# A change to a kernel

A Trainium2 kernel in Tile for eight cores. Each change is traced through the code before it is run; then its result is given, and at the end why.

## The inputs

From the reference program:

~~~python
D_MODEL = 1024
BATCH = 1
SEQ = 512
DEPTH = 1
HEAD_DIM = 64
N_FOX_HEADS = 8
N_DIL_HEADS = 8
FOX_WIDTH = N_FOX_HEADS * HEAD_DIM
DIL_WIDTH = N_DIL_HEADS * HEAD_DIM
MIX_WIDTH = FOX_WIDTH + DIL_WIDTH
IN_WIDTH = 3 * FOX_WIDTH + N_FOX_HEADS + 3 * DIL_WIDTH
DILATION_PATTERNS = ((128, 1), (512, 4), (2048, 16))
Q_BLOCK = 128
RMS_EPS = 1e-6
NEG_INF = -1e30
PEER_HEADS = 8
PEER_NKEYS = 128
PEER_EXPERTS = PEER_NKEYS * PEER_NKEYS
PEER_TOPK = 16
PEER_QDIM = 256
PEER_HALF = PEER_QDIM // 2
PEER_CHUNK = 128
kernel_name = "hybrid_fox_dilated_peer_block"
_drawn_inputs = setup_float32
def setup_float32(seed: int = 0) -> dict:
    key = jax.random.key(0)
    ks = jax.random.split(key, 14)
    f32 = jnp.float32
    sd = D_MODEL ** -0.5
    x = jax.random.normal(ks[0], (BATCH, SEQ, D_MODEL), f32)
    norm1_g = 1.0 + 0.05 * jax.random.normal(ks[1], (DEPTH, D_MODEL), f32)
    w_in = jnp.concatenate([
        sd * jax.random.normal(ks[2], (DEPTH, D_MODEL, 3 * FOX_WIDTH), f32),
        0.1 * sd * jax.random.normal(ks[3], (DEPTH, D_MODEL, N_FOX_HEADS), f32),
        sd * jax.random.normal(ks[4], (DEPTH, D_MODEL, 3 * DIL_WIDTH), f32),
    ], axis=-1)
    b_forget = 3.0 + 0.1 * jax.random.normal(ks[5], (DEPTH, N_FOX_HEADS), f32)
    w_out = MIX_WIDTH ** -0.5 * jax.random.normal(ks[6], (DEPTH, MIX_WIDTH, D_MODEL), f32)
    norm2_g = 1.0 + 0.05 * jax.random.normal(ks[7], (DEPTH, D_MODEL), f32)
    peer_wq = sd * jax.random.normal(ks[8], (DEPTH, D_MODEL, PEER_HEADS * PEER_QDIM), f32)
    peer_subkeys = PEER_HALF ** -0.5 * jax.random.normal(ks[9], (DEPTH, PEER_HEADS, 2, PEER_NKEYS, PEER_HALF), f32)
    peer_u = sd * jax.random.normal(ks[10], (DEPTH, PEER_EXPERTS, D_MODEL), f32)
    peer_v = (PEER_HEADS ** -0.5) * jax.random.normal(ks[11], (DEPTH, PEER_EXPERTS, D_MODEL), f32)
    normf_g = 1.0 + 0.05 * jax.random.normal(ks[12], (D_MODEL,), f32)
    return {"x": x, "norm1_g": norm1_g, "w_in": w_in, "b_forget": b_forget, "w_out": w_out,
            "norm2_g": norm2_g, "peer_wq": peer_wq, "peer_subkeys": peer_subkeys,
            "peer_u": peer_u, "peer_v": peer_v, "normf_g": normf_g}
def setup_float32(seed=0):
    import zlib
    import numpy as np
    out = dict(_drawn_inputs(seed))
    spreads = {}
    factors = {'b_forget': 23.76}
    for name, (base, spread) in spreads.items():
        noise = np.random.default_rng([zlib.crc32(name.encode()), seed]).standard_normal(out[name].shape)
        drawn = base * np.exp(spread * noise) if base else spread * noise
        out[name] = __import__('jax').numpy.asarray(drawn.astype(out[name].dtype))
    for name, factor in factors.items():
        out[name] = (out[name] * factor).astype(out[name].dtype)
    return out
def setup_inputs():
    return {k: jnp.asarray(v).astype(jnp.bfloat16) for k, v in setup_float32(0).items()}
~~~

## The kernel

This version passes the check below.

~~~python
import numpy as np
import ml_dtypes
from concourse import bass, mybir
F32 = mybir.dt.float32
BF = mybir.dt.bfloat16
U32 = mybir.dt.uint32
ALU = mybir.AluOpType
ACTF = mybir.ActivationFunctionType
AX = mybir.AxisListType
GROUPS = [list(range(8))]
ALL = ("core_a", "core_b", "hbm")
EPS = 1e-6
BIG = 1e30
def input_shard_spec():
    return {
        "b_forget": (None, ALL),
        "peer_wq": (None, None, ALL),
        "peer_subkeys": (None, ALL, None, None, None),
        "peer_u": (None, ALL, None),
        "peer_v": (None, ALL, None),
    }
def _dil_tables():
    dist = 384 + np.arange(128)[:, None] - np.arange(512)[None, :]
    mult = ((dist <= 128).astype(np.int32) + (dist % 4 == 0) + (dist % 16 == 0)) * (dist >= 0)
    out = np.empty((8, 128, 512), np.float32)
    for h in range(8):
        bias = np.log(np.maximum(mult, 1)) - 2.0 ** (-(h + 1)) * dist
        out[h] = -np.where(mult > 0, bias, -BIG)
    return out.reshape(8 * 128, 512)
def kernel(tc, ins, outs):
    nc = tc.nc
    out = outs[0]
    bf = ml_dtypes.bfloat16
    eye = np.eye(128, dtype=np.float32)
    seli = (np.arange(128)[:, None] % 16 == np.arange(128)[None, :] % 16)
    iot8 = np.tile(np.repeat(np.arange(128), 8), (128, 1))
    cbf = np.concatenate([eye, BIG * np.triu(np.ones((128, 128)), 1), seli], 1).astype(bf)
    c_iota = nc.inline_tensor(iot8.astype(bf), name="c_iota")
    c_bf = nc.inline_tensor(cbf, name="c_bf")
    cf = np.concatenate([np.triu(np.ones((128, 128))), np.ones((128, 128)), eye,
                         np.tile(np.arange(128), (128, 2)).astype(np.uint32).view(np.float32)], 1).astype(np.float32)
    c_f = nc.inline_tensor(cf, name="c_f")
    c_dil = nc.inline_tensor(_dil_tables(), name="c_dil")
    x = ins["x"][0]
    w_in = ins["w_in"][0]
    w_out = ins["w_out"][0]
    u_loc = ins["peer_u"][0]
    v_loc = ins["peer_v"][0]
    wq_loc = ins["peer_wq"][0]
    sk_loc = ins["peer_subkeys"][0, 0]
    sp = nc.sync.partition_id()
    with tc.sbuf_pool(name="const", bufs=1) as cp, tc.sbuf_pool(name="big", bufs=1) as bp, \
            tc.sbuf_pool(name="work", bufs=2) as wp, tc.sbuf_pool(name="ov", bufs=1) as ov, \
            tc.psum_pool(name="pst", bufs=2) as pst, tc.psum_pool(name="psa", bufs=4) as psa, \
            tc.psum_pool(name="psb", bufs=2) as psb:
        nc.scalar.preload_act_table_set("natural_log_exp_and_others")
        x_sb = ov.tile([128, 4, 1024], BF, name="x_sb", offset=32768)
        cbf_sb = cp.tile([128, 384], BF, name="cbf_sb")
        for t in range(4):
            nc.sync.dma_start(out=x_sb[:, t, :], in_=x[128 * t:128 * (t + 1), :])
            if t == 0:
                nc.sync.dma_start(out=cbf_sb[:], in_=c_bf[:, :])
        ident, mask_sb = cbf_sb[:, 0:128], cbf_sb[:, 128:256]
        sel_sb = cbf_sb[:, 256:384]
        grows = cp.tile([24, 128], BF, name="grows")
        nc.gpsimd.dma_start(out=grows[0:8, :], in_=ins["norm1_g"][0].rearrange("(o p) -> o p", p=128))
        nc.gpsimd.dma_start(out=grows[8:16, :], in_=ins["norm2_g"][0].rearrange("(o p) -> o p", p=128))
        nc.gpsimd.dma_start(out=grows[16:24, :], in_=ins["normf_g"].rearrange("(o p) -> o p", p=128))
        bfor = cp.tile([128, 1], BF, name="bfor")
        nc.gpsimd.dma_start(out=bfor[:], in_=ins["b_forget"][0:1, :].broadcast_to([128, 1]))
        w_sb = ov.tile([128, 8, 385], BF, name="w_sb", offset=57344)
        def load_w(i, c0, n):
            nc.sync.dma_start(out=w_sb[:, :, i:i + n],
                              in_=w_in[:, bass.ds(sp * n + c0, n)].rearrange("(o p) c -> p o c", p=128))
        load_w(128, 512, 64)
        load_w(192, 2056, 64)
        load_w(256, 1024, 64)
        load_w(320, 2568, 64)
        load_w(384, 1536, 1)
        load_w(0, 0, 64)
        load_w(64, 1544, 64)
        cf_sb = cp.tile([128, 640], F32, name="cf_sb")
        nc.sync.dma_start(out=cf_sb[:], in_=c_f[:, :])
        tri_sb, ones_sb, identf = cf_sb[:, 0:128], cf_sb[:, 128:256], cf_sb[:, 256:384]
        iotau_sb = cf_sb[:, 384:640].bitcast(U32).rearrange("p (a b) -> p a b", a=2)
        dil_sb = cp.tile([128, 512], F32, name="dil_sb")
        nc.sync.dma_start(out=dil_sb[:], in_=c_dil[bass.ds(sp * 128, 128), :])
        wo_sb = ov.tile([128, 8, 1024], BF, name="wo_sb", offset=98304)
        nc.sync.dma_start(out=wo_sb[0:64], in_=w_out[0:512, :].rearrange("(r p) d -> p r d", p=64))
        nc.sync.dma_start(out=wo_sb[64:128], in_=w_out[512:1024, :].rearrange("(r p) d -> p r d", p=64))
        xo_sb = bp.tile([64, 1024], BF, name="xo_sb")
        for t in range(4):
            nc.sync.dma_start(out=xo_sb[16 * t:16 * t + 16, :], in_=x[bass.ds(sp * 16 + 128 * t, 16), :])
        u_sb = ov.tile([128, 16, 1024], BF, name="u_sb", offset=0)
        for b in range(8):
            nc.sync.dma_start(out=u_sb[:, 2 * b:2 * b + 2, :],
                              in_=u_loc[256 * b:256 * (b + 1), :].rearrange("(i p) d -> p i d", p=128))
        wq_sb = bp.tile([128, 8, 256], BF, name="wq_sb")
        nc.sync.dma_start(out=wq_sb[:], in_=wq_loc.rearrange("(o p) c -> p o c", p=128))
        sk_sb = bp.tile([128, 2, 128], BF, name="sk_sb")
        nc.sync.dma_start(out=sk_sb[:], in_=sk_loc.rearrange("h k d -> k h d"))
        gfb = cp.tile([16, 1024], BF, name="gfb")
        nc.sync.dma_start(out=gfb[:], in_=ins["normf_g"][:].unsqueeze(0).broadcast_to([16, 1024]))
        iota_sb = cp.tile([128, 128, 8], BF, name="iota_sb")
        nc.sync.dma_start(out=iota_sb[:], in_=c_iota[:, :].rearrange("p (c t) -> p c t", t=8))
        epsc = cp.tile([128, 1], F32, name="epsc")
        nc.vector.memset(epsc[:], EPS)
        warm = cp.tile([128, 512], BF, name="warm")
        nc.vector.memset(warm[:], 0.0)
        wps = psb.tile([128, 512], F32, name="wps", tag="psb")
        for _ in range(14):
            nc.tensor.matmul(wps[:], lhsT=warm[:, 0:128], rhs=warm[:], start=True, stop=True)
        def rms_rstd(dst, ssq, n):
            nc.scalar.activation(dst, ssq, ACTF.Ln, bias=epsc[0:n, :], scale=1.0 / 1024)
            nc.scalar.activation(dst, dst, ACTF.Exp, scale=-0.5)
        ssq = cp.tile([128, 4], F32, name="ssq")
        rstd = cp.tile([128, 4], F32, name="rstd")
        xn = ov.tile([128, 4, 1024], BF, name="xn", offset=40960)
        xnT = ov.tile([128, 8, 512], BF, name="xnT", offset=49152)
        tps = [psa.tile([128, 2, 4, 128], BF, name="tp", tag="psa") for _ in range(4)]
        for t in range(4):
            junk = ov.tile([128, 1024], BF, name="junk", offset=65536 + 2048 * t)
            if t % 2 == 0:
                nc.scalar.activation(junk[:], x_sb[:, t, :], ACTF.Square, accum_out=ssq[:, t:t + 1])
            else:
                nc.vector.tensor_tensor_reduce(out=junk[:], in0=x_sb[:, t, :], in1=x_sb[:, t, :], scale=1.0, scalar=0.0,
                                               op0=ALU.mult, op1=ALU.add, accum_out=ssq[:, t:t + 1])
            rms_rstd(rstd[:, t:t + 1], ssq[:, t:t + 1], 128)
            nc.vector.tensor_scalar(out=xn[:, t, :], in0=x_sb[:, t, :], scalar1=rstd[:, t:t + 1], scalar2=None,
                                    op0=ALU.mult)
            for d in range(8):
                nc.tensor.transpose(tps[d // 2][:, d % 2, t, :], xn[:, t, 128 * d:128 * d + 128], ident)
        gps = pst.tile([128, 24], BF, name="gps", tag="pst")
        nc.tensor.transpose(gps[:], grows[:], ident[0:24, 0:24])
        gT = cp.tile([128, 24], F32, name="gT")
        nc.vector.tensor_copy(gT[:], gps[:])
        def evac_g(dst, ps, d, k):
            if k % 2:
                nc.scalar.activation(dst, ps, ACTF.Copy, scale=gT[:, d:d + 1])
            else:
                nc.vector.tensor_scalar(out=dst, in0=ps, scalar1=gT[:, d:d + 1], scalar2=None, op0=ALU.mult)
        for d in range(8):
            evac_g(xnT[:, d, :], tps[d // 2][:, d % 2].rearrange("p t c -> p (t c)"), d, d)
        qT = bp.tile([128, 512], BF, name="qT")
        kT = bp.tile([128, 512], BF, name="kT")
        def proj_qk(i, dst):
            ps = psb.tile([128, 512], F32, name="ps_qk", tag="psb")
            for d in range(8):
                nc.tensor.matmul(ps[:], lhsT=w_sb[:, d, 128 * i:128 * i + 128], rhs=xnT[:, d, :],
                                 start=(d == 0), stop=(d == 7))
            if i == 0:
                nc.scalar.activation(dst[:], ps[:], ACTF.Copy, scale=-0.125)
            else:
                nc.vector.tensor_copy(dst[:], ps[:])
        proj_qk(1, kT)
        vaug = bp.tile([128, 4, 2, 65], BF, name="vaug")
        nc.gpsimd.memset(vaug[:, :, :, 64:65], 1.0)
        zf = cp.tile([128, 4], F32, name="zf")
        for t in range(4):
            ps = psa.tile([128, 129], F32, name="ps_v", tag="psa")
            for d in range(8):
                nc.tensor.matmul(ps[:], lhsT=xnT[:, d, 128 * t:128 * t + 128], rhs=w_sb[:, d, 256:385],
                                 start=(d == 0), stop=(d == 7))
            nc.vector.tensor_scalar(out=zf[:, t:t + 1], in0=ps[:, 128:129], scalar1=bfor[:], scalar2=None,
                                    op0=ALU.add)
            nc.any.tensor_copy(vaug[:, t, :, 0:64], ps[:, 0:128].rearrange("p (a b) -> p a b", a=2))
        proj_qk(0, qT)
        az = cp.tile([128, 4], F32, name="az")
        nc.scalar.activation(az[:], zf[:], ACTF.Abs)
        nc.scalar.activation(az[:], az[:], ACTF.Exp, scale=-1.0)
        nc.scalar.activation(az[:], az[:], ACTF.Ln, bias=1.0)
        logf = cp.tile([128, 4], F32, name="logf")
        nc.vector.scalar_tensor_tensor(out=logf[:], in0=zf[:], scalar=0.0, in1=az[:], op0=ALU.min, op1=ALU.subtract)
        lpre = cp.tile([128, 4], F32, name="lpre")
        nc.vector.memset(lpre[:, 0:1], 0.0)
        for j in range(3):
            nc.vector.tensor_tensor(out=lpre[:, j + 1:j + 2], in0=lpre[:, j:j + 1], in1=logf[:, j:j + 1], op=ALU.add)
        ccol = cp.tile([128, 4], F32, name="ccol")
        cb = cp.tile([128, 512], F32, name="cb")
        def cumsum():
            cc_ps = psb.tile([128, 4], F32, name="cc_ps", tag="psb")
            nc.tensor.matmul(cc_ps[:], lhsT=tri_sb, rhs=logf[:], start=True, stop=False)
            nc.tensor.matmul(cc_ps[:], lhsT=ones_sb, rhs=lpre[:], start=False, stop=True)
            nc.vector.tensor_copy(ccol[:], cc_ps[:])
            cps = psb.tile([128, 512], F32, name="cps", tag="psb")
            for j in range(4):
                nc.tensor.matmul(cps[:, 128 * j:128 * j + 128], lhsT=ccol[:, j:j + 1].broadcast_to([128, 128]),
                                 rhs=identf, start=True, stop=True)
            nc.vector.tensor_copy(cb[:], cps[:])
        o_sb = bp.tile([128, 4, 128], BF, name="o_sb")
        def attend(qb, hd):
            W = 128 * (qb + 1)
            pr = slice(64 * hd, 64 * hd + 64)
            s_ps = psa.tile([128, 512], F32, name="s_ps", tag="psa")
            nc.tensor.matmul(s_ps[:, 0:W], lhsT=qT[pr, 128 * qb:128 * qb + 128], rhs=kT[pr, 0:W],
                             start=True, stop=(hd == 1))
            if hd == 0:
                nc.tensor.matmul(s_ps[:, W - 128:W], lhsT=ident, rhs=mask_sb, start=False, stop=True)
            s_sb = wp.tile([128, 512], F32, name="s_sb", bufs=3)
            nm = wp.tile([128, 1], F32, name="nm", bufs=4)
            bias = cb[:, 0:W] if hd == 0 else dil_sb[:, 512 - W:512]
            nc.vector.tensor_tensor_reduce(out=s_sb[:, 0:W], in0=s_ps[:, 0:W], in1=bias, scale=1.0, scalar=3e38,
                                           op0=ALU.add, op1=ALU.min, accum_out=nm[:])
            p_sb = wp.tile([128, 512], BF, name="p_sb", bufs=3)
            nc.scalar.activation(p_sb[:, 0:W], s_sb[:, 0:W], ACTF.Exp, bias=nm[:], scale=-1.0)
            pt_ps = pst.tile([128, 512], BF, name="pt_ps", tag="pst")
            for kb in range(qb + 1):
                nc.tensor.transpose(pt_ps[:, 128 * kb:128 * kb + 128], p_sb[:, 128 * kb:128 * kb + 128], ident)
            pT = wp.tile([128, 512], BF, name="pT", bufs=3)
            nc.any.tensor_copy(pT[:, 0:W], pt_ps[:, 0:W])
            o_ps = psb.tile([128, 65], F32, name="o_ps", tag="psb")
            for kb in range(qb + 1):
                nc.tensor.matmul(o_ps[:], lhsT=pT[:, 128 * kb:128 * kb + 128], rhs=vaug[:, kb, hd, :],
                                 start=(kb == 0), stop=(kb == qb))
            rz = wp.tile([128, 1], F32, name="rz", bufs=4)
            nc.vector.reciprocal(rz[:], o_ps[:, 64:65])
            nc.vector.tensor_scalar(out=o_sb[:, qb, 64 * hd:64 * hd + 64], in0=o_ps[:, 0:64], scalar1=rz[:],
                                    scalar2=None, op0=ALU.mult)
        cumsum()
        for qb, hd in [(3, 1), (2, 1), (3, 0), (1, 1), (2, 0), (0, 1), (1, 0), (0, 0)]:
            attend(qb, hd)
        mx = ov.tile([16, 8, 4, 128], BF, name="mx", offset=40960)
        with tc.collective(replica_groups=GROUPS, shared_outs=[mx[:]], sems=1, stream="e1") as cc:
            inc = cc.remote_dma_broadcast_einops(mx[:], o_sb[:], remote_sem=cc.sems[0],
                                                 rearrange="R (S p) t h -> S p R t h")
            cc.wait_inc(cc.sems[0], inc, acquire=[mx[:]])
        uT = ov.tile([128, 16, 8, 128], BF, name="uT", offset=65536)
        def u_block(i):
            up = pst.tile([128, 8, 128], BF, name="up", tag="pst")
            for d in range(8):
                last = nc.tensor.transpose(up[:, d, :], u_sb[:, i, 128 * d:128 * d + 128], ident)
            nc.any.tensor_copy(uT[:, i, :, :], up[:])
            return last
        for i in range(3):
            last = u_block(i)
        mt_ps = pst.tile([128, 8, 4, 16], BF, name="mt_ps", tag="pst")
        with tc.issue_after(last.ins):
            for r in range(8):
                for t in range(4):
                    nc.tensor.transpose(mt_ps[:, r, t, :], mx[:, r, t, :], ident[0:16, 0:16])
        mT = bp.tile([128, 8, 64], BF, name="mT")
        nc.vector.tensor_copy(mT[:], mt_ps[:].rearrange("p r t q -> p r (t q)"))
        h_sb = bp.tile([64, 1024], F32, name="h_sb")
        ssq2 = cp.tile([64, 2], F32, name="ssq2")
        xn2 = bp.tile([64, 1024], BF, name="xn2")
        hps = []
        for n in range(2):
            cs = slice(512 * n, 512 * n + 512)
            h_ps = psa.tile([64, 512], F32, name="h_ps", tag="psa")
            nc.tensor.matmul(h_ps[:], lhsT=ident[0:64, 0:64], rhs=xo_sb[:, cs], start=True, stop=False)
            for r in range(8):
                nc.tensor.matmul(h_ps[:], lhsT=mT[:, r, :], rhs=wo_sb[:, r, cs], start=False, stop=(r == 7))
            junk2 = wp.tile([64, 512], BF, name="junk2")
            nc.scalar.activation(junk2[:], h_ps[:], ACTF.Square, accum_out=ssq2[:, n:n + 1])
            hps.append(h_ps)
        nc.vector.tensor_tensor(out=ssq2[:, 0:1], in0=ssq2[:, 0:1], in1=ssq2[:, 1:2], op=ALU.add)
        rstd2 = cp.tile([64, 1], F32, name="rstd2")
        rms_rstd(rstd2[:], ssq2[:, 0:1], 64)
        nc.vector.tensor_scalar(out=xn2[:, 0:512], in0=hps[0][:], scalar1=rstd2[:], scalar2=None, op0=ALU.mult)
        nc.scalar.activation(xn2[:, 512:1024], hps[1][:], ACTF.Copy, scale=rstd2[:])
        for n in range(2):
            nc.vector.tensor_copy(h_sb[:, 512 * n:512 * n + 512], hps[n][:])
        xg = ov.tile([128, 4, 1024], BF, name="xg", offset=49152)
        with tc.collective(replica_groups=GROUPS, shared_outs=[xg[:]], sems=1, stream="e2") as cc:
            inc = cc.remote_dma_broadcast_einops(xg[:], xn2[:], remote_sem=cc.sems[0],
                                                 repeat="R (t p) d -> S (R p) t d", sizes={"t": 4})
            cc.wait_inc(cc.sems[0], inc, acquire=[xg[:]])
        for i in range(3, 9):
            last = u_block(i)
        skT = bp.tile([128, 2, 128], BF, name="skT")
        skp = pst.tile([128, 2, 128], BF, name="skp", tag="pst")
        for p in range(2):
            nc.tensor.transpose(skp[:, p, :], sk_sb[:, p, :], ident)
        nc.any.tensor_copy(skT[:], skp[:])
        xT = bp.tile([128, 8, 512], BF, name="xT")
        with tc.issue_after(last.ins):
            for dd in range(4):
                tp = psa.tile([128, 2, 4, 128], BF, name="tp", tag="psa")
                for e in range(2):
                    d = 2 * dd + e
                    for t in range(4):
                        nc.tensor.transpose(tp[:, e, t, :], xg[:, t, 128 * d:128 * d + 128], ident)
                    evac_g(xT[:, d, :], tp[:, e].rearrange("p t c -> p (t c)"), d + 8, d)
        rects = [(0, 1, 16), (1, 1, 8), (2, 2, 5), (4, 4, 3), (8, 8, 1)]
        NC_ = sum(n * b for _, n, b in rects)
        rrs = []
        for half in range(2):
            q2 = bp.tile([128, 2, 256], BF, name="q2", bufs=2)
            ps = psb.tile([128, 2, 256], F32, name="ps_q2", tag="psb")
            for p in range(2):
                for d in range(8):
                    nc.tensor.matmul(ps[:, p, :], lhsT=wq_sb[:, d, 128 * p:128 * p + 128],
                                     rhs=xT[:, d, 256 * half:256 * half + 256], start=(d == 0), stop=(d == 7))
                if p == 0:
                    nc.scalar.copy(q2[:, p, :], ps[:, p, :])
                else:
                    nc.vector.tensor_copy(q2[:, p, :], ps[:, p, :])
            vals = bp.tile([128, 2, 2, 16], F32, name="vals", bufs=2)
            for t in range(2):
                s_ps = psb.tile([128, 2, 128], F32, name="sc_ps", tag="psb")
                for p in range(2):
                    nc.tensor.matmul(s_ps[:, p, :], lhsT=q2[:, p, 128 * t:128 * t + 128], rhs=skT[:, p, :],
                                     start=True, stop=True)
                pk = wp.tile([128, 2, 128], F32, name="pk")
                nc.vector.scalar_tensor_tensor(out=pk[:].bitcast(U32), in0=s_ps[:].bitcast(U32), scalar=0xFFFFFF80,
                                               in1=iotau_sb, op0=ALU.bitwise_and, op1=ALU.bitwise_or)
                for p in range(2):
                    nc.vector.max(out=vals[:, t, p, 0:8], in_=pk[:, p, :])
                    pk2 = wp.tile([128, 128], F32, name="pk2")
                    nc.vector.match_replace(out=pk2[:], in_to_replace=vals[:, t, p, 0:8], in_values=pk[:, p, :],
                                            imm_value=-3e38)
                    nc.vector.max(out=vals[:, t, p, 8:16], in_=pk2[:])
            idx = bp.tile([128, 2, 2, 16], U32, name="idx", bufs=2)
            nc.vector.tensor_scalar(out=idx[:], in0=vals[:].bitcast(U32), scalar1=127, scalar2=None,
                                    op0=ALU.bitwise_and)
            nc.vector.tensor_scalar(out=idx[:, :, 0, :], in0=idx[:, :, 0, :], scalar1=7, scalar2=None,
                                    op0=ALU.logical_shift_left)
            dv = bp.tile([128, 2, 2, 16], F32, name="dv", bufs=2)
            nc.vector.tensor_tensor(out=dv[:], in0=vals[:], in1=vals[:, :, :, 0:1].broadcast_to([128, 2, 2, 16]),
                                    op=ALU.subtract)
            nc.vector.tensor_scalar(out=dv[:, :, 0, :], in0=dv[:, :, 0, :], scalar1=-0.015625, scalar2=None,
                                    op0=ALU.add)
            cd = bp.tile([128, 2, NC_], F32, name="cd", bufs=2)
            ci = bp.tile([128, 2, NC_], U32, name="ci", bufs=2)
            o = 0
            for a0, n, b in rects:
                src_a = dv[:, :, 0, a0:a0 + n].unsqueeze(3).broadcast_to([128, 2, n, b])
                src_b = dv[:, :, 1, 0:b].unsqueeze(2).broadcast_to([128, 2, n, b])
                ia = idx[:, :, 0, a0:a0 + n].unsqueeze(3).broadcast_to([128, 2, n, b])
                ib = idx[:, :, 1, 0:b].unsqueeze(2).broadcast_to([128, 2, n, b])
                dsti = slice(o, o + n * b)
                nc.vector.tensor_tensor(out=cd[:, :, dsti].rearrange("p t (a b) -> p t a b", a=n), in0=src_a,
                                        in1=src_b, op=ALU.add)
                nc.vector.tensor_tensor(out=ci[:, :, dsti].rearrange("p t (a b) -> p t a b", a=n), in0=ia,
                                        in1=ib, op=ALU.bitwise_or)
                o += n * b
            nc.vector.scalar_tensor_tensor(out=cd[:].bitcast(U32), in0=cd[:].bitcast(U32), scalar=0xFFFFC000,
                                           in1=ci[:], op0=ALU.bitwise_and, op1=ALU.bitwise_or)
            top = bp.tile([128, 2, 16], F32, name="top", bufs=2)
            for t in range(2):
                nc.vector.max(out=top[:, t, 0:8], in_=cd[:, t, :])
                cd2 = wp.tile([128, NC_], F32, name="cd2")
                nc.vector.match_replace(out=cd2[:], in_to_replace=top[:, t, 0:8], in_values=cd[:, t, :],
                                        imm_value=-3e38)
                nc.vector.max(out=top[:, t, 8:16], in_=cd2[:])
            ge = bp.tile([128, 2, 16], F32, name="ge", bufs=2)
            gz = bp.tile([128, 2], F32, name="gz", bufs=2)
            nc.scalar.activation(ge[:], top[:], ACTF.Exp)
            ids = bp.tile([128, 2, 2, 16], U32, name="ids", bufs=2)
            nc.vector.tensor_scalar(out=ids[:, 0], in0=top[:].bitcast(U32), scalar1=7, scalar2=127,
                                    op0=ALU.logical_shift_right, op1=ALU.bitwise_and)
            nc.vector.tensor_scalar(out=ids[:, 1], in0=top[:].bitcast(U32), scalar1=127, scalar2=None,
                                    op0=ALU.bitwise_and)
            rt = bp.tile([128, 2, 48], BF, name="rt", bufs=2)
            nc.vector.tensor_copy(rt[:, :, 0:32].rearrange("p t (j k) -> p j t k", j=2), ids[:])
            nc.vector.tensor_reduce(out=gz[:], in_=ge[:], axis=AX.X, op=ALU.add)
            nc.vector.reciprocal(gz[:], gz[:])
            nc.vector.tensor_tensor(out=rt[:, :, 32:48], in0=ge[:], in1=gz[:].unsqueeze(2).broadcast_to([128, 2, 16]),
                                    op=ALU.mult)
            rr = bp.tile([16, 8, 2, 48], BF, name="rr", bufs=2)
            with tc.collective(replica_groups=GROUPS, shared_outs=[rr[:]], sems=1, stream=f"e3{half}") as cc:
                inc = cc.remote_dma_broadcast_einops(rr[:], rt[:], remote_sem=cc.sems[0],
                                                     rearrange="R (S q) t f -> S q R t f")
                cc.wait_inc(cc.sems[0], inc, acquire=[rr[:]])
            rrs.append(rr)
        for i in range(9, 16):
            u_block(i)
        v_sb = ov.tile([128, 16, 1024], BF, name="v_sb", offset=0)
        for b in range(4):
            nc.sync.dma_start(out=v_sb[:, 4 * b:4 * b + 4, :],
                              in_=v_loc[512 * b:512 * (b + 1), :].rearrange("(i p) d -> p i d", p=128))
        aT = ov.tile([128, 16, 512], BF, name="aT", offset=32768)
        def hid(lo, hi):
            for i in range(lo, hi):
                ps = psa.tile([128, 512], F32, name="hid_ps", tag="psa")
                for d in range(8):
                    last = nc.tensor.matmul(ps[:], lhsT=uT[:, i, d, :], rhs=xT[:, d, :], start=(d == 0), stop=(d == 7))
                lastg = nc.scalar.activation(aT[:, i, :], ps[:], ACTF.Gelu)
            return last, lastg
        grs = []
        def gates(half, after):
            rr = rrs[half]
            ro_ps = pst.tile([128, 3, 2, 16], BF, name="ro_ps", tag="pst")
            rc = bp.tile([16, 2, 3, 8, 16], BF, name="rc", bufs=2)
            with tc.issue_after(after.ins):
                for t in range(2):
                    nc.vector.tensor_copy(rc[:, t].rearrange("q j r k -> q r j k"),
                                          rr[:, :, t, :].rearrange("q r (j k) -> q r j k", j=3))
                    for j in range(3):
                        nc.tensor.transpose(ro_ps[:, j, t, :], rc[:, t, j].rearrange("q r k -> q (r k)"),
                                            ident[0:16, 0:16])
            ro = bp.tile([128, 3, 32], BF, name="ro", bufs=2)
            nc.vector.tensor_copy(ro[:], ro_ps[:].rearrange("p j t q -> p j (t q)"))
            gT_sb = ov.tile([128, 8, 16, 32], BF, name="gT_sb", offset=49152 + 8192 * half)
            for q in range(4):
                oh = wp.tile([128, 2, 128, 8], BF, name="oh", bufs=3)
                def bc(j):
                    return ro[:, j, 8 * q:8 * q + 8].unsqueeze(1).broadcast_to([128, 128, 8])
                nc.vector.tensor_tensor(out=oh[:, 0], in0=iota_sb[:], in1=bc(0), op=ALU.is_equal)
                nc.vector.tensor_tensor(out=oh[:, 1], in0=iota_sb[:], in1=bc(1), op=ALU.is_equal)
                lastv = nc.vector.tensor_tensor(out=oh[:, 1], in0=oh[:, 1], in1=bc(2), op=ALU.mult)
                for g in range(2):
                    g_ps = psb.tile([128, 4, 128], F32, name="g_ps", tag="psb")
                    for tt in range(4):
                        t = 4 * g + tt
                        nc.tensor.matmul(g_ps[:, tt, :], lhsT=oh[:, 1, :, t], rhs=oh[:, 0, :, t],
                                         start=True, stop=True)
                    t0 = 8 * q + 4 * g
                    nc.any.tensor_copy(gT_sb[:, :, :, t0:t0 + 4].rearrange("p s i t -> p t (s i)"), g_ps[:])
            gr = ov.tile([128, 8, 16, 32], BF, name="gr", offset=98304 + 8192 * half)
            with tc.collective(replica_groups=GROUPS, shared_outs=[gr[:]], sems=1, stream=f"e4{half}") as cc:
                inc = cc.remote_dma_broadcast_einops(gr[:], gT_sb[:], remote_sem=cc.sems[0],
                                                     rearrange="R p S i t -> S p R i t")
                cc.wait_inc(cc.sems[0], inc, acquire=[gr[:]])
            grs.append(gr)
            return lastv
        h, _ = hid(0, 5)
        gates(0, h)
        h, _ = hid(5, 9)
        lastv = gates(1, h)
        _, lastg = hid(9, 16)
        h16 = ov.tile([16, 4, 1024], F32, name="h16", offset=49152)
        for t in range(4):
            nc.sync.dma_start(out=h16[:, t, :], in_=h_sb[16 * t:16 * t + 16, :])
        with tc.issue_after(lastv.ins):
            for half in range(2):
                for i in range(16):
                    a = aT[:, i, 256 * half:256 * half + 256].rearrange("p (t s q) -> p t s q", t=2, s=8)
                    nc.vector.tensor_tensor(out=a, in0=a,
                                            in1=grs[half][:, :, i, :].rearrange("p s (t q) -> p t s q", t=2),
                                            op=ALU.mult)
        with tc.issue_after(lastg.ins):
            nc.scalar.preload_act_table_set("natural_log_exp_and_others")
        for t in range(4):
            pe_sb = ov.tile([128, 2, 512], BF, name="pe_sb", offset=65536 + 8192 * t)
            rs = ov.tile([128, 2, 512], BF, name="rs", offset=67584 + 8192 * t)
            hf = wp.tile([16, 2, 512], F32, name="hf", bufs=1)
            ssf = wp.tile([16, 2], F32, name="ssf")
            for n in range(2):
                ps = psa.tile([128, 512], F32, name="pe_ps", tag="psa")
                for i in range(16):
                    nc.tensor.matmul(ps[:], lhsT=aT[:, i, 128 * t:128 * t + 128],
                                     rhs=v_sb[:, i, 512 * n:512 * n + 512], start=(i == 0), stop=(i == 15))
                nc.scalar.copy(pe_sb[:, n, 0:256], ps[:, 0:256])
                nc.vector.tensor_copy(pe_sb[:, n, 256:512], ps[:, 256:512])
                with tc.collective(replica_groups=GROUPS, shared_outs=[rs[:, n, :]], sems=1, stream=f"e5{t}{n}") as cc:
                    inc = cc.remote_dma_broadcast_einops(rs[:, n, :], pe_sb[:, n, :], remote_sem=cc.sems[0],
                                                         rearrange="R (S p) d -> S (R p) d")
                    cc.wait_inc(cc.sems[0], inc, acquire=[rs[:, n, :]])
                rd = psb.tile([128, 512], F32, name="rd_ps", tag="psb")
                nc.tensor.matmul(rd[:], lhsT=sel_sb, rhs=rs[:, n, :], start=True, stop=True)
                nc.vector.tensor_tensor(out=hf[:, n, :], in0=rd[0:16, :], in1=h16[:, t, 512 * n:512 * n + 512], op=ALU.add)
                jf = wp.tile([16, 512], F32, name="jf")
                nc.scalar.activation(jf[:], hf[:, n, :], ACTF.Square, accum_out=ssf[:, n:n + 1])
            nc.vector.tensor_tensor(out=ssf[:, 0:1], in0=ssf[:, 0:1], in1=ssf[:, 1:2], op=ALU.add)
            rf = wp.tile([16, 1], F32, name="rf")
            rms_rstd(rf[:], ssf[:, 0:1], 16)
            of = ov.tile([16, 1024], BF, name="of", offset=69632 + 8192 * t)
            nc.vector.scalar_tensor_tensor(out=of[:], in0=hf[:].rearrange("p n c -> p (n c)"), scalar=rf[:],
                                           in1=gfb[:], op0=ALU.mult, op1=ALU.mult)
            og = ov.tile([128, 1024], BF, name="og", offset=71680 + 8192 * t)
            with tc.collective(replica_groups=GROUPS, shared_outs=[og[:]], sems=1, stream=f"e6{t}") as cc:
                inc = cc.remote_dma_broadcast_einops(og[:], of[:], remote_sem=cc.sems[0],
                                                     repeat="R p d -> S (R p) d")
                cc.wait_inc(cc.sems[0], inc, acquire=[og[:]])
            nc.sync.dma_start(out=out[0, 128 * t:128 * t + 128, :], in_=og[:])
~~~

## The check

Each version is built for the chip and then run in the instruction-level simulator with its race detector on. The run must end, and the outputs must be finite and agree with the reference within bounds. A version can fail by a data race, a semaphore race, a deadlock, NaN or inf, wrong values, a read of memory that it has not written, or a refusal by the build. The simulator fills memory that was never written with NaN and refuses most reads of bytes that still belong to an earlier tile. Tile gives a tile its slot at its first write; tiles of one tag take their slots in the order in which the code first writes them, while other ready work may be reordered; a deadlock over slots is found when the kernel is built. The race detector takes semaphore waits and drains, with what follows from them, as order. Queue order serves between TensorE's matmuls and transposes, except in the row-tile case below; on another engine it does not order a compute instruction's write after an earlier compute instruction's read, whatever the distance. It also counts as data races, when nothing orders them, two engines on one PSUM bank and 32-partition quadrant, reads included; two matmuls from different row tiles of one tiling mode into one bank and quadrant; and two Pool instructions in which different Q7 cores both read or both write the same 16 partitions, the cores being counted from each operand's start partition. A wait on an engine's compute instruction covers its earlier compute instructions. Most reads of SBUF or PSUM bytes last written under another tensor's name are refused, padding included.

## Change 1, to the kernel above

~~~diff
--- before.py
+++ after.py
@@ -58,7 +58,7 @@
         cbf_sb = cp.tile([128, 384], BF, name="cbf_sb")
         for t in range(4):
             nc.sync.dma_start(out=x_sb[:, t, :], in_=x[128 * t:128 * (t + 1), :])
-            if t == 0:
+            if t == 2:
                 nc.sync.dma_start(out=cbf_sb[:], in_=c_bf[:, :])
         ident, mask_sb = cbf_sb[:, 0:128], cbf_sb[:, 128:256]
         sel_sb = cbf_sb[:, 256:384]
@@ -74,11 +74,11 @@
                               in_=w_in[:, bass.ds(sp * n + c0, n)].rearrange("(o p) c -> p o c", p=128))
         load_w(128, 512, 64)
         load_w(192, 2056, 64)
+        load_w(0, 0, 64)
+        load_w(64, 1544, 64)
         load_w(256, 1024, 64)
         load_w(320, 2568, 64)
         load_w(384, 1536, 1)
-        load_w(0, 0, 64)
-        load_w(64, 1544, 64)
         cf_sb = cp.tile([128, 640], F32, name="cf_sb")
         nc.sync.dma_start(out=cf_sb[:], in_=c_f[:, :])
         tri_sb, ones_sb, identf = cf_sb[:, 0:128], cf_sb[:, 128:256], cf_sb[:, 256:384]
@@ -91,14 +91,16 @@
         xo_sb = bp.tile([64, 1024], BF, name="xo_sb")
         for t in range(4):
             nc.sync.dma_start(out=xo_sb[16 * t:16 * t + 16, :], in_=x[bass.ds(sp * 16 + 128 * t, 16), :])
-        u_sb = ov.tile([128, 16, 1024], BF, name="u_sb", offset=0)
-        for b in range(8):
-            nc.sync.dma_start(out=u_sb[:, 2 * b:2 * b + 2, :],
-                              in_=u_loc[256 * b:256 * (b + 1), :].rearrange("(i p) d -> p i d", p=128))
         wq_sb = bp.tile([128, 8, 256], BF, name="wq_sb")
         nc.sync.dma_start(out=wq_sb[:], in_=wq_loc.rearrange("(o p) c -> p o c", p=128))
         sk_sb = bp.tile([128, 2, 128], BF, name="sk_sb")
         nc.sync.dma_start(out=sk_sb[:], in_=sk_loc.rearrange("h k d -> k h d"))
+        u_sb = ov.tile([128, 16, 1024], BF, name="u_sb", offset=0)
+        def load_u(lo, hi):
+            for b in range(lo, hi):
+                nc.sync.dma_start(out=u_sb[:, 2 * b:2 * b + 2, :],
+                                  in_=u_loc[256 * b:256 * (b + 1), :].rearrange("(i p) d -> p i d", p=128))
+        load_u(0, 3)
         gfb = cp.tile([16, 1024], BF, name="gfb")
         nc.sync.dma_start(out=gfb[:], in_=ins["normf_g"][:].unsqueeze(0).broadcast_to([16, 1024]))
         iota_sb = cp.tile([128, 128, 8], BF, name="iota_sb")
@@ -108,7 +110,7 @@
         warm = cp.tile([128, 512], BF, name="warm")
         nc.vector.memset(warm[:], 0.0)
         wps = psb.tile([128, 512], F32, name="wps", tag="psb")
-        for _ in range(14):
+        for _ in range(11):
             nc.tensor.matmul(wps[:], lhsT=warm[:, 0:128], rhs=warm[:], start=True, stop=True)
         def rms_rstd(dst, ssq, n):
             nc.scalar.activation(dst, ssq, ACTF.Ln, bias=epsc[0:n, :], scale=1.0 / 1024)
@@ -135,7 +137,7 @@
         gT = cp.tile([128, 24], F32, name="gT")
         nc.vector.tensor_copy(gT[:], gps[:])
         def evac_g(dst, ps, d, k):
-            if k % 2:
+            if k in (1, 4, 6):
                 nc.scalar.activation(dst, ps, ACTF.Copy, scale=gT[:, d:d + 1])
             else:
                 nc.vector.tensor_scalar(out=dst, in0=ps, scalar1=gT[:, d:d + 1], scalar2=None, op0=ALU.mult)
@@ -153,6 +155,7 @@
             else:
                 nc.vector.tensor_copy(dst[:], ps[:])
         proj_qk(1, kT)
+        proj_qk(0, qT)
         vaug = bp.tile([128, 4, 2, 65], BF, name="vaug")
         nc.gpsimd.memset(vaug[:, :, :, 64:65], 1.0)
         zf = cp.tile([128, 4], F32, name="zf")
@@ -164,7 +167,6 @@
             nc.vector.tensor_scalar(out=zf[:, t:t + 1], in0=ps[:, 128:129], scalar1=bfor[:], scalar2=None,
                                     op0=ALU.add)
             nc.any.tensor_copy(vaug[:, t, :, 0:64], ps[:, 0:128].rearrange("p (a b) -> p a b", a=2))
-        proj_qk(0, qT)
         az = cp.tile([128, 4], F32, name="az")
         nc.scalar.activation(az[:], zf[:], ACTF.Abs)
         nc.scalar.activation(az[:], az[:], ACTF.Exp, scale=-1.0)
@@ -176,17 +178,16 @@
         for j in range(3):
             nc.vector.tensor_tensor(out=lpre[:, j + 1:j + 2], in0=lpre[:, j:j + 1], in1=logf[:, j:j + 1], op=ALU.add)
         ccol = cp.tile([128, 4], F32, name="ccol")
-        cb = cp.tile([128, 512], F32, name="cb")
         def cumsum():
             cc_ps = psb.tile([128, 4], F32, name="cc_ps", tag="psb")
             nc.tensor.matmul(cc_ps[:], lhsT=tri_sb, rhs=logf[:], start=True, stop=False)
             nc.tensor.matmul(cc_ps[:], lhsT=ones_sb, rhs=lpre[:], start=False, stop=True)
             nc.vector.tensor_copy(ccol[:], cc_ps[:])
-            cps = psb.tile([128, 512], F32, name="cps", tag="psb")
+            cps = psa.tile([128, 512], F32, name="cps", tag="psa")
             for j in range(4):
                 nc.tensor.matmul(cps[:, 128 * j:128 * j + 128], lhsT=ccol[:, j:j + 1].broadcast_to([128, 128]),
                                  rhs=identf, start=True, stop=True)
-            nc.vector.tensor_copy(cb[:], cps[:])
+            return cps
         o_sb = bp.tile([128, 4, 128], BF, name="o_sb")
         def attend(qb, hd):
             W = 128 * (qb + 1)
@@ -212,26 +213,30 @@
             for kb in range(qb + 1):
                 nc.tensor.matmul(o_ps[:], lhsT=pT[:, 128 * kb:128 * kb + 128], rhs=vaug[:, kb, hd, :],
                                  start=(kb == 0), stop=(kb == qb))
-            rz = wp.tile([128, 1], F32, name="rz", bufs=4)
-            nc.vector.reciprocal(rz[:], o_ps[:, 64:65])
-            nc.vector.tensor_scalar(out=o_sb[:, qb, 64 * hd:64 * hd + 64], in0=o_ps[:, 0:64], scalar1=rz[:],
-                                    scalar2=None, op0=ALU.mult)
-        cumsum()
-        for qb, hd in [(3, 1), (2, 1), (3, 0), (1, 1), (2, 0), (0, 1), (1, 0), (0, 0)]:
+            nc.vector.tensor_scalar(out=o_sb[:, qb, 64 * hd:64 * hd + 64], in0=o_ps[:, 0:64],
+                                    scalar1=o_ps[:, 64:65], scalar2=None, op0=ALU.divide)
+        cb = cumsum()
+        for qb, hd in [(3, 1), (2, 1), (1, 1), (3, 0), (2, 0), (0, 1), (1, 0), (0, 0)]:
             attend(qb, hd)
+        nc.vector.tensor_copy(u_sb[0:1, 6:16:2, 0:1], o_sb[0:1, 0, 0:1].unsqueeze(1).broadcast_to([1, 5, 1]))
+        load_u(3, 8)
         mx = ov.tile([16, 8, 4, 128], BF, name="mx", offset=40960)
         with tc.collective(replica_groups=GROUPS, shared_outs=[mx[:]], sems=1, stream="e1") as cc:
             inc = cc.remote_dma_broadcast_einops(mx[:], o_sb[:], remote_sem=cc.sems[0],
                                                  rearrange="R (S p) t h -> S p R t h")
             cc.wait_inc(cc.sems[0], inc, acquire=[mx[:]])
         uT = ov.tile([128, 16, 8, 128], BF, name="uT", offset=65536)
-        def u_block(i):
+        def u_block(i, after=None):
             up = pst.tile([128, 8, 128], BF, name="up", tag="pst")
             for d in range(8):
                 last = nc.tensor.transpose(up[:, d, :], u_sb[:, i, 128 * d:128 * d + 128], ident)
-            nc.any.tensor_copy(uT[:, i, :, :], up[:])
+            if after is None:
+                nc.any.tensor_copy(uT[:, i, :, :], up[:])
+            else:
+                with tc.issue_after(after[i % 2].ins):
+                    (nc.scalar.copy if i % 2 else nc.vector.tensor_copy)(uT[:, i, :, :], up[:])
             return last
-        for i in range(3):
+        for i in range(4):
             last = u_block(i)
         mt_ps = pst.tile([128, 8, 4, 16], BF, name="mt_ps", tag="pst")
         with tc.issue_after(last.ins):
@@ -256,17 +261,18 @@
         nc.vector.tensor_tensor(out=ssq2[:, 0:1], in0=ssq2[:, 0:1], in1=ssq2[:, 1:2], op=ALU.add)
         rstd2 = cp.tile([64, 1], F32, name="rstd2")
         rms_rstd(rstd2[:], ssq2[:, 0:1], 64)
-        nc.vector.tensor_scalar(out=xn2[:, 0:512], in0=hps[0][:], scalar1=rstd2[:], scalar2=None, op0=ALU.mult)
-        nc.scalar.activation(xn2[:, 512:1024], hps[1][:], ACTF.Copy, scale=rstd2[:])
-        for n in range(2):
-            nc.vector.tensor_copy(h_sb[:, 512 * n:512 * n + 512], hps[n][:])
+        aft0 = nc.vector.tensor_scalar(out=xn2[:, 0:512], in0=hps[0][:], scalar1=rstd2[:], scalar2=None, op0=ALU.mult)
+        aft1 = nc.scalar.activation(xn2[:, 512:1024], hps[1][:], ACTF.Copy, scale=rstd2[:])
+        with tc.issue_after(aft0.ins):
+            for n in range(2):
+                nc.vector.tensor_copy(h_sb[:, 512 * n:512 * n + 512], hps[n][:])
         xg = ov.tile([128, 4, 1024], BF, name="xg", offset=49152)
         with tc.collective(replica_groups=GROUPS, shared_outs=[xg[:]], sems=1, stream="e2") as cc:
             inc = cc.remote_dma_broadcast_einops(xg[:], xn2[:], remote_sem=cc.sems[0],
                                                  repeat="R (t p) d -> S (R p) t d", sizes={"t": 4})
             cc.wait_inc(cc.sems[0], inc, acquire=[xg[:]])
-        for i in range(3, 9):
-            last = u_block(i)
+        for i in range(4, 9):
+            last = u_block(i, (aft0, aft1))
         skT = bp.tile([128, 2, 128], BF, name="skT")
         skp = pst.tile([128, 2, 128], BF, name="skp", tag="pst")
         for p in range(2):
~~~

### Trace

1. Hunks in order.
 - `cbf_sb` load moves from after x block 0 to after x block 2.
 - `load_w(0..)` and `load_w(64..)` move ahead of the v and forget columns of `w_sb`.
 - `wq_sb` and `sk_sb` load before `u_sb`; `load_u(0, 3)` loads u blocks 0–5 only.
 - Warm-up matmuls into `wps` drop from 14 to 11.
 - `evac_g` uses ScalarE for k in 1, 4, 6.
 - `proj_qk(0, qT)` moves before the v loop (tag psb).
 - SBUF `cb` disappears; `cps` moves from tag psb to psa (4 slots), is returned, and becomes `cb`.
 - `rz` disappears; a divide takes `o_ps[:, 64:65]` as its scalar.
 - Attend order changes; a tiny `tensor_copy` writes `u_sb`, then `load_u(3, 8)` follows.
 - `u_block` gains `after`; four u blocks precede `mt_ps`.
 - `aft0` and `aft1` order the `h_sb` copies and the evacuations of u blocks 4–8.

2. Load reordering. `ident` comes from `cbf_sb`, whose DMA still precedes the first transpose in code. Every column of `w_sb` is still loaded: 128–191, 192–255, 0–63, 64–127, 256–319, 320–383, 384. The readers `w_sb[:, d, 0:128]`, `128:256` and `256:385` are covered. Fewer warm-ups affect nothing that reads `wps`. This closes.

3. `evac_g`. Channels d = 0 and d = 1 share one `tp` tile and use VectorE and ScalarE; d = 4 and d = 5 now use ScalarE then VectorE, and likewise 6 and 7. Could two engines collide in a bank? Each pair accesses one tile, and Tile serializes accesses by two engines to one bank within a tensor. `gT[:, d:d + 1]` is fp32 [128, 1], written before either use. Closed.

4. Tag psb. First writes run `wps`, `ps_qk`(k), `ps_qk`(q), `cc_ps`, then `o_ps` eight times. Each tile has its reader directly after it and none is held across another's need. `cumsum` needs one psb slot. Closed.

5. Tag psa, four slots. First writes: four `tp`, four `ps_v`, `cps`, then eight `s_ps`. `cps` is read by (3,0), (2,0), (1,0) and (0,0), so it lives until the last attend. Does that jam the slots? Slots come from a free pool: `cps` holds one and three remain. (3,1), (2,1), (1,1) take those; (3,0) takes the slot freed once (3,1)'s reduction is done, and that reduction reads `dil_sb`, not `cps`. A middle trip, (2,0), takes a slot freed by (2,1); the last, (0,0), takes any freed slot. Then `cps` is released and the two `h_ps` tiles follow. No cycle.

6. Reader of the new `cb`. In `attend`: `bias = cb[:, 0:W] if hd == 0 else dil_sb[:, 512 - W:512]`, then `nc.vector.tensor_tensor_reduce(out=s_sb[:, 0:W], in0=s_ps[:, 0:W], in1=bias, ...)`. `s_ps` is a PSUM tile of tag psa. `cb = cumsum()` now returns `cps`, also PSUM. For (3,0), W = 512: in0 is a whole bank of PSUM and in1 another whole bank. For (2,0) W = 384, for (0,0) W = 128; the same placement each time. For hd = 1, in1 remains SBUF.

7. Is that legal? The Trainium skill's page on PSUM says a VectorE instruction may take at most one tensor input from PSUM, and that given two, trn2 reads the second as zeros without an error. Its exemptions are pointer scalars and the two match-value pairs. `bias` is a full [128, W] tensor operand of a reduce, so no exemption applies. Four instructions break the rule on every schedule.

8. Would the zeros show in the output? `b_forget` is about 3 times 23.76, near 71, with spread about 2.4; the projected part of `zf` is about 0.1 in spread. Then `az` is Abs ≈ 71, Exp(-71) ≈ 1e-31, Ln(1 + 1e-31) = 0 in fp32. `logf` = min(z, 0) − 0 = 0, so `lpre`, `ccol` and `cps` are zero up to table error. A second input read as zeros therefore gives nearly the same scores as the true one. Wrong values are thus improbable from this line: either the operand rule is enforced when the kernel is built, or the line passes unnoticed. The enforcing line is not printed.

9. Divide. `in0=o_ps[:, 0:64]`, `scalar1=o_ps[:, 64:65]`: both PSUM, but the second is a pointer scalar, which does not count under the same rule. It is fp32, one value per partition. Column 64 is the sum of `p_sb` against the 1.0 column of `vaug`; its largest term is exp(0) = 1, so it is positive. Finite; closed.

10. The write into `u_sb`. `u_sb[0:1, 6:16:2, 0:1]` selects blocks 6, 8, 10, 12, 14: five, matching `[1, 5, 1]`. The source `o_sb[0:1, 0, 0:1]` is written by attend(0,0) before it. `load_u(3, 8)` with b = 3 writes blocks 6–7, b = 5 blocks 10–11, b = 7 blocks 14–15, each overlapping one written element, so Tile makes every DMA wait on the copy. All 16 blocks end loaded: b = 0..2 gives 0–5. `u_block(0..3)` reads only blocks 0–3. Address range 0 to 32768 is under no other live tile. Closed.

11. Tag pst, two slots. After eight `pt_ps`: `up` 0–3, `mt_ps`, `up` 4–8, `skp`. `up` 0–3 are evacuated without any `after`. `mt_ps` is released by the `mT` copy. `up` 4 and `up` 5 may then fill both slots while their copies wait on `aft0` and `aft1`. Does `aft0` need a pst slot? It needs `rstd2`, which needs both `h_ps`, which need `mT`; `mt_ps` got its slot before `up` 4. `up` 6 waits for `up` 4's or `up` 5's copy, whichever frees its slot first; even blocks follow `aft0` on VectorE, odd blocks follow `aft1` on ScalarE. `after[i % 2]` names the engine that performs the copy. No cycle.

12. `h_sb` copies after `aft0`: both on VectorE, reading `hps` that stay live. `aft1` reads `hps[1]` on ScalarE while a VectorE copy reads the same bank later; Tile serializes the pair. Closed.

13. Weighing. Slots, ordering and initialization all close. The one fault is certain on every schedule: the hd = 0 reduction takes `s_ps` and `cps`, both PSUM tensor inputs. Because the cumulative term is almost exactly zero for these inputs, a silent zero read would hardly be seen, so a visible failure would have to be an operand refusal at build. That refusal is the forecast, with real room for a pass if nothing enforces the rule.

Verdict before the run: the build refuses it (chance of passing: 39 in 100).

### Result

The version was refused by the build.

~~~text
AssertionError: custom_op TENSOR_TENSOR_REDUCE_ADD_MIN: in0 and in1 are both PSUM; copy one to SBUF first
~~~

## Trying a fix

Steps 6 and 7 found this fault: in0 is `s_ps`, in1 is `cps` returned as `cb`, set off by `return cps`. The repair must supply the SBUF copy named by the message; inside `cumsum`, one copy serves all four hd = 0 reductions.

~~~diff
--- before.py
+++ after.py
@@ -188,5 +188,7 @@
                 nc.tensor.matmul(cps[:, 128 * j:128 * j + 128], lhsT=ccol[:, j:j + 1].broadcast_to([128, 128]),
                                  rhs=identf, start=True, stop=True)
-            return cps
+            cb_sb = cp.tile([128, 512], F32, name="cb_sb")
+            nc.vector.tensor_copy(cb_sb[:], cps[:])
+            return cb_sb
         o_sb = bp.tile([128, 4, 128], BF, name="o_sb")
         def attend(qb, hd):
~~~

Each hd = 0 reduction again has one PSUM and one SBUF input, and `cps` frees its psa slot after one copy. The 2048 bytes per partition are those the passing kernel gave `cb`, while `rz` is gone, so space should hold. The refusal came at (3,0), after three attends with the divide had been traced; a later refusal of its PSUM scalar, or a race in the reordered u loads, is the remaining, smaller risk. Chance of passing: 86 in 100.

The patched version stopped with an error in the simulator.

~~~text
concourse.bass_interp.WorkerFailure: Worker process crashed during simulation: 1 (exit code 1), 2 (exit code 1), 3 (exit code 1), 4 (exit code 1), 5 (exit code 1), 6 (exit code 1), 7 (exit code 1), 8 (exit code 1)
Worker 1 raised NotImplementedError: DVE TensorScalarPtr wait:S[PE_88]>=121 out=[dt.bfloat16@o_sb_332_set+448:[[512, 128], [1, 64]]] in=[dt.float32@o_ps_358_set:[[65, 128], [1, 64]], dt.float32@o_ps_358_set+64:[[65, 128], [1, 1]]] op0=AluOpType.divide reverse0=False op1=AluOpType.bypass reverse1=False apply_transpose=False is_tensor_scalar_addr=False is_scalar_tensor_tensor=False is_tensor_tensor_scan=False negate_second_output=False  update:S[DVE_88]++1 layer=timed_kernel: divide has no VectorE implementation on trn2 (neuron-cc rejects it); use GpSimd
(The other workers' errors are in this exception's `raised`, and on stderr.)
~~~

### A second try, on top of the first

The first fault is gone: the two-PSUM refusal no longer appears, and all eight workers reach simulation, where a fault hidden until then shows. The message names `o_sb` +448 as output, which is 128 * 3 + 64, so qb = 3, hd = 1, the first attend; its scalar is `o_ps` +64. `op0=ALU.divide` has no VectorE implementation on trn2. The change set this off by replacing `rz` with a divide, and step 9 judged only the scalar's placement and sign, not the operation. GpSimd, which the message suggests, cannot read `o_ps`, since the Trainium skill's page on PSUM denies it that memory. The repair must supply supported VectorE operations: a reciprocal of column 64 into SBUF, then a multiply, as before the change. No other printed line divides.

~~~diff
--- before.py
+++ after.py
@@ -216,6 +216,8 @@
                 nc.tensor.matmul(o_ps[:], lhsT=pT[:, 128 * kb:128 * kb + 128], rhs=vaug[:, kb, hd, :],
                                  start=(kb == 0), stop=(kb == qb))
-            nc.vector.tensor_scalar(out=o_sb[:, qb, 64 * hd:64 * hd + 64], in0=o_ps[:, 0:64],
-                                    scalar1=o_ps[:, 64:65], scalar2=None, op0=ALU.divide)
+            rz = wp.tile([128, 1], F32, name="rz", bufs=4)
+            nc.vector.reciprocal(rz[:], o_ps[:, 64:65])
+            nc.vector.tensor_scalar(out=o_sb[:, qb, 64 * hd:64 * hd + 64], in0=o_ps[:, 0:64], scalar1=rz[:],
+                                    scalar2=None, op0=ALU.mult)
         cb = cumsum()
         for qb, hd in [(3, 1), (2, 1), (1, 1), (3, 0), (2, 0), (0, 1), (1, 0), (0, 0)]:
~~~

The reciprocal and the multiply are the passing kernel's own instructions, so each attend normalizes as it did there. `rz` and `cb_sb` take the space that `rz` and `cb` took before the change. What remains unproven in the simulator is the rest of the change: the copy into `u_sb` before `load_u(3, 8)`, the new `issue_after` edges and the altered slot order. The trace closes these, which leaves a moderate risk of a third hidden fault. Chance of passing: 86 in 100.

The patched version passed the check.

The run confirms one PSUM input per reduction, and the reciprocal with multiply on VectorE; the other hunks passed together, none proven alone, and the patched version was not run on a chip. It cures the fault, giving up the copy-free `cb` and the removal of `rz`. The second cause says step 9 judged "only the scalar's placement and sign"; step 9 also says "It is fp32, one value per partition."

## Why change 1 failed

A VectorE instruction takes at most one tensor input from PSUM; the Trainium skill states this on its page on PSUM, and the build enforces it for this reduction. Before the change, `nc.vector.tensor_copy(cb[:], cps[:])` kept the bias in SBUF. The second fault has its own rule, from the simulator's message: the divide operation has no VectorE implementation on trn2. `nc.vector.reciprocal` and `ALU.mult` kept the earlier kernel clear of it.

On a chip. The build refuses this version, so no program exists and nothing reaches a chip.

The trace in hindsight. The forecast was right, for the real cause: step 6 found the two PSUM operands and step 7 applied the rule to four instructions, which the recount confirms. Step 8 left open whether the build enforces that rule; the message settles that it does for this reduction.

Step 9 closed the divide wrongly: it checked the operand but not whether VectorE has the operation. Step 13's "The one fault" is therefore false, and its room for a pass was too wide, since the divide would have stopped the simulator even without the refusal. Step 4 errs in one detail: it gives every psb tile a reader directly after it, but no line reads `wps`; its slot finding does not turn on that.

The refusal did not test the slot and ordering findings of steps 4, 5, 10, 11 and 12. The patched version keeps those lines and passed, but its SBUF copy frees `cps` early, so the long life of `cps` in step 5 stays untested.

To carry over. When a change removes a PSUM-to-SBUF copy and hands the PSUM tile on, list the memory of every tensor input of each VectorE reader, because two tensor inputs from PSUM are not allowed, while a pointer scalar does not count; and for each new operation, check that the engine implements it.
